# A change to a kernel

A Trainium2 kernel in raw Bass. Each change is traced through the code before it is run; then its result is given, and at the end why.

## The inputs

From the reference program:

~~~python
D_MODEL = 1024
BATCH = 1
SEQ = 256
DEPTH = 2
CTX_LEN = 256
GRID_W = 64
D_MIX = D_MODEL
DIFF_HEADS = 4
DIFF_HEAD_DIM = 32
DIFF_V_DIM = 2 * DIFF_HEAD_DIM
DIFF_WIDTH = DIFF_HEADS * DIFF_V_DIM
HGRN_HEADS = 4
HGRN_K = 128
HGRN_V = 128
HGRN_WIDTH = HGRN_HEADS * HGRN_V
HGRN_CHUNK = 32
SWA_Q_HEADS = 4
SWA_KV_HEADS = 2
SWA_GROUP = SWA_Q_HEADS // SWA_KV_HEADS
SWA_HEAD_DIM = 64
SWA_WIDTH = SWA_Q_HEADS * SWA_HEAD_DIM
WINDOW = 128
Q_BLOCK = 128
D_FF = 2816
N_EXPERTS = 8
TOP_K = 2
ROPE_BASE = 10000.0
NORM_EPS = 1e-6
IN_SIZES = (DIFF_WIDTH,) * 3 + (HGRN_WIDTH,) * 5 + (SWA_WIDTH, SWA_KV_HEADS * SWA_HEAD_DIM, SWA_KV_HEADS * SWA_HEAD_DIM)
D_IN = sum(IN_SIZES)
N_DENSE = (DEPTH + 1) // 2
N_MOE = DEPTH // 2
F32 = jnp.float32
kernel_name = 'hymba_style_diffusion_hybrid_trunk'
_drawn_inputs = setup_inputs
def setup_inputs(seed: int = 0) -> dict:
    key = jax.random.key(seed)
    ks = jax.random.split(key, 24)
    nrm = lambda k, shape, s: jax.random.normal(k, shape, F32) * s
    gain = lambda k, shape: 1.0 + 0.02 * jax.random.normal(k, shape, F32)
    return {
        'x': nrm(ks[0], (BATCH, SEQ, D_MODEL), 1.0),
        'c': nrm(ks[1], (BATCH, D_MODEL), 1.0),
        'ctx': nrm(ks[2], (BATCH, CTX_LEN, D_MODEL), 1.0),
        'c_ctx': nrm(ks[3], (D_MODEL,), 1.0),
        'ada_w': nrm(ks[4], (DEPTH, D_MODEL, 6 * D_MODEL), 0.5 * D_MODEL ** -0.5),
        'ada_b': nrm(ks[5], (DEPTH, 6 * D_MODEL), 0.02),
        'norm_mix_g': gain(ks[6], (DEPTH, D_MODEL)),
        'norm_ffn_g': gain(ks[7], (DEPTH, D_MODEL)),
        'w_in': nrm(ks[8], (DEPTH, D_MODEL, D_IN), D_MODEL ** -0.5),
        'w_out': nrm(ks[9], (DEPTH, D_MIX, D_MODEL), D_MIX ** -0.5),
        'diff_qk_norm_g': gain(ks[10], (DEPTH, 2, DIFF_HEAD_DIM)),
        'diff_lambda': nrm(ks[11], (DEPTH, 4, DIFF_HEAD_DIM), 0.1),
        'diff_subln_g': gain(ks[12], (DEPTH, DIFF_V_DIM)),
        'hgrn_lb_logits': nrm(ks[13], (2, DEPTH, HGRN_WIDTH), 0.5),
        'hgrn_norm_g': gain(ks[14], (DEPTH, HGRN_V)),
        'swa_qk_norm_g': gain(ks[15], (DEPTH, 2, SWA_HEAD_DIM)),
        'swa_sink': nrm(ks[16], (DEPTH, SWA_Q_HEADS), 0.5),
        'ffn_w1': nrm(ks[17], (N_DENSE, D_MODEL, D_FF), D_MODEL ** -0.5),
        'ffn_w3': nrm(ks[18], (N_DENSE, D_MODEL, D_FF), D_MODEL ** -0.5),
        'ffn_w2': nrm(ks[19], (N_DENSE, D_FF, D_MODEL), D_FF ** -0.5),
        'moe_router': nrm(ks[20], (N_MOE, D_MODEL, N_EXPERTS), D_MODEL ** -0.5),
        'moe_w1': nrm(ks[21], (N_MOE, N_EXPERTS, D_MODEL, D_FF), D_MODEL ** -0.5),
        'moe_w3': nrm(ks[22], (N_MOE, N_EXPERTS, D_MODEL, D_FF), D_MODEL ** -0.5),
        'moe_w2': nrm(ks[23], (N_MOE, N_EXPERTS, D_FF, D_MODEL), D_FF ** -0.5),
    }
def setup_inputs(seed=0):
    import zlib
    import numpy as np
    out = dict(_drawn_inputs(seed))
    spreads = {}
    factors = {'norm_mix_g': 6.389,
     'norm_ffn_g': 3.872,
     'diff_qk_norm_g': 8.0,
     'diff_lambda': 2.712,
     'diff_subln_g': 50.52,
     'hgrn_lb_logits': 8.0,
     'hgrn_norm_g': 6.904,
     'swa_qk_norm_g': 8.0,
     'swa_sink': 8.0}
    for name, (base, spread) in spreads.items():
        noise = np.random.default_rng([zlib.crc32(name.encode()), seed]).standard_normal(out[name].shape)
        drawn = base * np.exp(spread * noise) if base else spread * noise
        out[name] = jnp.asarray(drawn.astype(out[name].dtype))
    for name, factor in factors.items():
        out[name] = (out[name] * factor).astype(out[name].dtype)
    return out
~~~

## The kernel

This version passes the check below. Parts that the changes do not touch are left out, as marked.

~~~python
from contextlib import ExitStack
import math
import numpy as np
import concourse.bass as bass
import concourse.mybir as mybir
F32 = mybir.dt.float32
U8 = mybir.dt.uint8
BF16 = mybir.dt.bfloat16
I32 = mybir.dt.int32
ALU = mybir.AluOpType
ACT = mybir.ActivationFunctionType
AX = mybir.AxisListType
P = 128
D = 1024
KC = D // P
NT = 4
CTX_TILES, LAT_TILES = (0, 1), (2, 3)
DEPTH = 2
D_IN = 3840
D_FF = 2816
FC = D_FF // P
N_EXP = 8
EPS = 1e-6
GRID_W = 64
WINDOW = 128
NH = 4
# ... lines 27 to 32 left out
K_AT = {k: sum(K_WIDTH[j] for j in range(k)) for k in K_WIDTH}
# ... lines 34 to 82 left out
def trunk(nc, t):
    ctx = ExitStack()
    with ctx:
# ... lines 86 to 88 left out
        def S(name):
            if name not in sems:
                sems[name] = ctx.enter_context(nc.semaphore(name))
            return sems[name]
        X = sb("X", [P, NT, D])
# ... lines 94 to 98 left out
        MT = sb("MT", [P, DEPTH, 6, KC, 2])
        SC = sb("SC", [P, KC, 32])
        VECS = sb("VECS", [P, 48])
# ... lines 102 to 110 left out
        LBT = sb("LBT", [P, 6, 2, NH])
        LAM = sb("LAM", [P, DEPTH, 6])
        ROUT = sb("ROUT", [P, KC, N_EXP])
        NEGH = sb("NEGH", [P, 64])
        STAT = sb("STAT", [P, 3, 96])
        PS = ctx.enter_context(nc.psum_tensor("PS", [P, 8, 512], F32))
        def B(i):
            return PS[:, i, :]
        def kc(name, w=None):
            return K[:, K_AT[name]:K_AT[name] + (w or K_WIDTH[name])]
        ident = kc(K_ID)
        def A(at, *shape):
            n = int(np.prod(shape))
            a = int(at * 256)
            v = ARENA[:, a:a + n]
            names = "abcde"[:len(shape)]
            if len(shape) == 1:
                return v
            return v.rearrange(f"p ({' '.join(names)}) -> p {' '.join(names)}", **dict(zip(names[1:], shape[1:])))
        ST = A(100, NH, 512)
# ... lines 131 to 140 left out
        AQK = A(88, NT, 512)
        AV = A(96, NT, 256)
# ... lines 143 to 149 stand in the diff
        QKT = A(108, 4, 512)
        CT = A(116, 3, 512)
        AST = A(122, 6, 32, 2)
        EX = A(24, 4, 2, 512)
# ... lines 154 to 160 stand in the diff
        YT = A(24, 2, 512)
        ADAB = [A(124, 512), A(101, 512)]
        MROW = [A(126, 512), A(103, 512)]
        def parts(at, kib, *shape):
            v = ARENA[:, 256 * at:256 * (at + kib)].bitcast(BF16).rearrange(
# ... lines 166 to 191 left out
        RAW_AT = {"R0": A(129, KC, 512), "R1": A(145, KC, 512), "E0": A(40, KC, 512), "E1": A(72, KC, 512),
# ... lines 193 to 195 left out
        free = {6: ("norm_tp", KC)}
        loads = {place: 0 for place in RAW_AT}
        slot_users = {"W": [], "H": []}
        items = {}
        def rows_of(v):
            return v.rearrange("p k n -> p (k n)").rearrange("p (c n) -> p c n", n=D)
        def item(key, place, pieces, used, split=False, part=lambda v: v):
            loads[place] += 16 * len(pieces)
# ... lines 204 to 209 stand in the diff
            for b in BLOCKS[place]:
                free[b] = used
            if split:
                kind = "H" if place[0] == "H" else "W"
                users = slot_users[kind]
                hi, lo = (HSPLIT if kind == "H" else WSPLIT)[len(users) % 2]
                it["number"] = len(slot_users["H"]) + len(slot_users["W"]) + 1
# ... lines 217 to 223 left out
        def cols(w, a, n):
            return w.rearrange("(k p) n -> p k n", p=P)[:, :, a:a + n]
# ... lines 226 to 238 left out
        def ada_item(L, j, place):
            i, kk = divmod(j, 4)
            src = t["ada_w"][L].rearrange("(k p) n -> p k n", p=P)[:, 2 * kk:2 * kk + 2, 2048 * i:2048 * i + 2048]
# ... lines 242 to 247 left out
        for L in range(DEPTH):
# ... lines 249 to 252 left out
            for g, key in enumerate(dict.fromkeys(u[0] for u in units)):
                c0, w = next((u[3], u[4]) for u in units if u[0] == key)
                last = max(i for i, u in enumerate(units) if u[0] == key)
                if key == "c":
# ... lines 257 to 262 stand in the diff
                if L == 0:
                    for j in {1: (4, 5, 6, 7), 2: (8, 9), 3: (10, 11)}.get(g, ()):
# ... lines 265 to 272 left out
            if L == 0:
                for key in FFN_LOADS:
                    n = key[-1]
                    place = {"w1": "R0", "w3": "R0", "ada": "R1", "w2": f"R{n % 2}"}[key[0]]
                    if key[0] == "ada":
                        ada_item(1, n, place)
                    elif key[0] == "w2":
                        rows = min(4 * P, D_FF - 4 * P * n)
                        src = t["ffn_w2"][0][4 * P * n:4 * P * n + rows, :].rearrange("(c p) n -> p c n", p=P)
# ... lines 282 to 288 left out
        def raw_full(eng, key):
            it = items[key]
            eng.wait_ge(S(f"ring_full_{it['place']}"), it["full"])
            return it["raw"]
        def act_split(act, key):
            it, raw = items[key], raw_full(act, key)
            if it["slot_free"]:
                act.wait_ge(S(it["slot_free"][0]), it["slot_free"][1])
            act.activation(it["hi"], raw, ACT.Copy).then_inc(S("split_hi"), 1)
        def dve_split(dve, key):
            it = items[key]
            dve.wait_ge(S("split_hi"), it["number"])
            dve.tensor_tensor(it["lo"], it["raw"], it["hi"], ALU.subtract).then_inc(S("split_lo"), 1)
        def pe_parts(pe, key):
            it = items[key]
            pe.wait_ge(S("split_lo"), it["number"])
# ... lines 305 to 307 left out
        ENG = ("pe", "act", "dve", "pool")
        stage_count = {e: 0 for e in ENG}
        def stage_end(eng, me):
            eng.drain().then_inc(S(f"{me}_stage_done"), 1)
            stage_count[me] += 1
            for other in ENG:
                if other != me:
                    eng.wait_ge(S(f"{other}_stage_done"), stage_count[me])
# ... lines 316 to 329 left out
        for L in range(DEPTH):
# ... lines 331 to 335 left out
        def pe_ada_mm(pe, L, j):
            i, kk = divmod(j, 4)
            w = ada_view(raw_full(pe, ("ada", L, j)))
            ps = B(ADA_ACC)
            if kk == 0:
                if 3 * L + i >= 1:
                    pe.wait_ge(S("ada_row"), 3 * L + i)
                if (L, i) in ((0, 2), (1, 0)):
                    pe.wait_ge(S("ada_cp"), ada_first[L, i])
            for n in range(2):
                for g in range(4):
                    mm = pe.matmul(ps[32 * g:32 * g + 32, :], SC[:, 2 * kk + n, :], w[:, n, 512 * g:512 * g + 512],
                                   start=kk == 0 and n == 0, stop=kk == 3 and n == 1)
            if kk == 0:
                if i == 0:
                    pe.wait_ge(S("adab_loaded"), 16 * (L + 1))
                for g in range(4):
                    at = K_AT[K_E12] + 2 * (4 * i + g)
                    mm = pe.matmul(ps[32 * g:32 * g + 2, :], K[0:12, at:at + 2], ADAB[L][0:12, :], start=False, stop=False)
            mm.then_inc(S("ada_mm"), 1)
        def act_ada_row(act, L, i):
            act.wait_ge(S("ada_mm"), 12 * L + 4 * i + 4)
            if 3 * L + i >= 1:
                act.wait_ge(S("ada_spread"), ada_first[L, i])
            act.activation(MROW[L], B(ADA_ACC), ACT.Copy).then_inc(S("ada_row"), 1)
        def pe_ada_spread(pe, L, i, step):
            kind, g, r = ada_steps(L, i)[step]
            n, b = ada_first[L, i] + step, ada_bank(L, i)
            if step == 0:
                pe.wait_ge(S("ada_row"), 3 * L + i + 1)
            if n >= 1:
                pe.wait_ge(S("ada_cp"), n)
            if kind == "turned":
                for c in range(4):
                    mm = pe.matmul(B(b)[:, 8 * c:8 * c + 8], MROW[L][:, P * c:P * c + P], kc(K_SEL8), start=True, stop=True)
            else:
                rows = slice(32 * g, 32 * g + 2)
                sel = K[rows, K_AT[K_SELT] + P * r:K_AT[K_SELT] + P * r + P]
                mm = pe.matmul(B(b), sel, MROW[L][rows, :], start=True, stop=True)
            mm.then_inc(S("ada_spread"), 1)
        def dve_ada_cp(dve, L, i, step):
# ... lines 377 to 383 left out
            src = B(b)[:, 0:32].rearrange("p (c m h r) -> p m h c r", c=4, m=2, h=2)
            for m in {0: (0, 1), 1: (3,), 2: (4,)}[i]:
                ins = dve.tensor_copy(MT[:, L, m, :, :].rearrange("p (h c) r -> p h c r", h=2), src[:, m % 2])
            ins.then_inc(S("ada_cp"), 1)
        def dve_ada_gain(dve, L, m):
            g = {1: GMIX, 4: GFFN}[m]
            dve.wait_ge(S("ada_cp"), ada_first[L, 0 if m == 1 else 2] + 1)
            dve.scalar_tensor_tensor(out=MT[:, L, m, :, :], in0=MT[:, L, m, :, :], scalar=1.0, in1=bc(g[:, L, :], 2, 2),
# ... lines 392 to 401 stand in the diff
                    act.wait_ge(S("ffn_added"), 2 * x + 2)
                if which == 1:
                    act.wait_ge(S("o_added"), since(L, "o_added") + len(tt) + j + 1)
                act.activation(SQX[v][:, x, :], X[:, x, :], ACT.Square,
                               accum_out=STAT[:, 0, x:x + 1]).then_inc(S("norm_ss"), 1)
# ... lines 407 to 422 stand in the diff
                act.wait_ge(S(n + "tp"), KC * v + k + 1)
                for r in sorted({x // 2 for x in tt}):
                    act.activation(normed(v, k, r), B(turn_bank(v, k))[:, 256 * r:256 * r + 256], ACT.Identity,
                                   bias=MT[:, L, 3 * which, k, r:r + 1],
                                   scale=MT[:, L, 3 * which + 1, k, r:r + 1]).then_inc(S(n + "ht_act"), 1)
        def pool_norm(pool, v):
            n, (L, which) = "norm_", divmod(v, 2)
# ... lines 430 to 451 stand in the diff
                dve.wait_ge(S(n + "tp"), KC * v + k + 1)
                for r in sorted({x // 2 for x in tt}):
                    dve.tensor_scalar(normed(v, k, r), B(turn_bank(v, k))[:, 256 * r:256 * r + 256],
                                      MT[:, L, 3 * which + 1, k, r:r + 1], MT[:, L, 3 * which, k, r:r + 1],
                                      ALU.mult, ALU.add).then_inc(S(n + "ht_dve"), 1)
        def pe_norm(pe, L, which):
            n, tt, v = "norm_", norm_tiles(L, which), 2 * L + which
# ... lines 459 to 473 stand in the diff
        def proj_places(L):
            seen = {"act": 0, "dve": 0}
            for n, (key, u, kind, c0, w, eng) in enumerate(proj_units(L)):
                i = seen[eng]
                seen[eng] += 1
                bank = FILL_BANKS[(n - FIRST) % 2] if n >= FIRST else i % 4 if eng == "act" else 4 + i % 3
                yield key, u, kind, w, eng, bank, i
# ... lines 481 to 483 left out
        for i, at in ((1, (6, 6, 6, 7, 7)), (2, (16, 16, 17, 17, 18))):
# ... lines 485 to 489 left out
        def pe_proj_mm(pe, L, n, k):
            key, u, kind, w, eng, bank, i = list(proj_places(L))[n]
# ... lines 492 to 498 left out
        def pe_proj_first(pe, L):
            for n, (key, u, kind, w, eng, bank, i) in enumerate(list(proj_places(L))[:FIRST]):
# ... lines 501 to 514 stand in the diff
        def pe_proj_fill(pe, L, step):
            j, k = divmod(step, KC)
            if k == 0:
                key, u, kind, w, eng, bank, i = list(proj_places(L))[FIRST + j]
                if key == "bi" and u == 0 or key == "bg" and u == proj_units(L)[-1][1] - (NT if L == 0 else 2) + 1:
                    raw_full(pe, (key, L))
# ... lines 521 to 525 left out
        def act_proj_one(act, L, n):
            key, u, kind, w, eng, bank, i = list(proj_places(L))[n]
# ... lines 528 to 534 left out
            else:
                d = 0 if key == "bff" else 1
                act.activation(FG[d][:, u, :], B(bank), ACT.Sigmoid)
                act.activation(KE[d][:, u, :], B(bank), ACT.Sigmoid, scale=-1.0).then_inc(S("proj_act"), 1)
        def act_proj_first(act, L):
            if L == 0:
                act_ada_row(act, 0, 1)
            for n in range(2 * NT, 5 * NT):
                if L == 0 and n == 3 * NT:
                    act_ada_row(act, 0, 2)
                act_proj_one(act, L, n)
        def dve_proj_one(dve, L, n):
            key, u, kind, w, eng, bank, i = list(proj_places(L))[n]
            part = proj_part(L, key, u, w)
            dve.wait_ge(S("proj_mm"), since(L, "proj_mm") + n + 1)
# ... lines 550 to 555 stand in the diff
                if L == 0 and n == 7:
                    for step in range(3, 5):
                        dve_ada_cp(dve, 0, 1, step)
# ... lines 559 to 568 left out
        def dve_qk(dve, L):
# ... lines 570 to 576 left out
            dve.tensor_reduce(STAT[:, 0, 0:64], TMP.rearrange("p a (g d) -> p (a g) d", d=32), AX.X, ALU.add).then_inc(S(n + "ss"), 1)
            dve.tensor_reduce(STAT[:, 0, 64:88].rearrange("p (a g) -> p a g", g=6),
                              TMP2[:, :, 0:384].rearrange("p a (g d) -> p a g d", d=64), AX.X, ALU.add).then_inc(S(n + "ss"), 1)
            dve.wait_ge(S(n + "rstd"), since(L, n + "rstd") + 2)
            dve.tensor_tensor(a3, a3, bc(STAT[:, 2, 0:64], 2, 32), ALU.mult).then_inc(S(n + "x"), 1)
            for x in range(NT):
                v = CQKV[:, x, 0:384].rearrange("p (g d) -> p g d", d=64)
                dve.tensor_tensor(v, v, bc(STAT[:, 2, 64 + 6 * x:70 + 6 * x], 2, 64), ALU.mult).then_inc(S(n + "x"), 1)
# ... lines 585 to 593 left out
        def pool_qk(pool, L):
            n = "qk_"
            pool.wait_ge(S(n + "ss"), since(L, n + "ss") + 2)
            pool.tensor_scalar(STAT[:, 1, 0:64], STAT[:, 0, 0:64], 1.0 / 32, EPS, ALU.mult, ALU.add).then_inc(S(n + "ms"), 1)
            pool.tensor_scalar(STAT[:, 1, 64:88], STAT[:, 0, 64:88], 1.0 / 64, EPS, ALU.mult, ALU.add).then_inc(S(n + "ms"), 1)
            pool.wait_ge(S(n + "ms"), since(L, n + "ms") + 2)
            pool.tensor_tensor(STAT[:, 2, 0:64], STAT[:, 1, 0:64], NEGH[:, :], ALU.pow).then_inc(S(n + "rstd"), 1)
            pool.tensor_tensor(STAT[:, 2, 64:88], STAT[:, 1, 64:88], NEGH[:, 0:24], ALU.pow).then_inc(S(n + "rstd"), 1)
# ... lines 602 to 622 left out
        PAIRS = [slice(0, 2), slice(2, 4)]
# ... lines 624 to 676 left out
        def pe_levels(pe, L):
            ts = list(tiles(L))
            for n_level in range(-1, len(LEVELS)):
                for p in range(2):
# ... lines 681 to 688 left out
                    at = 2 * (n_level + 1) + p
                    if at >= 3:
                        pe.wait_ge(S(f"h{1 - p}_taken"), since(L, f"h{1 - p}_taken") + (at - 3) // 2 + 1)
# ... lines 692 to 704 left out
        def act_levels(act, L):
            taken = 0
# ... lines 707 to 715 left out
        def dve_take(dve, L, p, n_level):
# ... lines 717 to 720 left out
            src = PS[:, bank:bank + 2, a:].rearrange("p g (x t) -> p g x t", t=P)
            dst = ST[:, PAIRS[p], a:].rearrange("p g (x t) -> p g x t", t=P)
# ... lines 723 to 741 left out
        def pool_levels(pool, L):
# ... lines 743 to 745 left out
            for n_level in range(len(LEVELS)):
                for p in range(2):
# ... lines 748 to 764 stand in the diff
        ORDER = [(0, 1, 2, 3), (1, 0, 3, 2)]
        def pe_states(pe, L):
# ... lines 767 to 797 left out
        def act_states(act, L):
            n = "s_"
            rows, nt = out_rows(L)
# ... lines 801 to 807 left out
            for j in range(nt):
                act.wait_ge(S(n + "o"), since(L, n + "o") + j + 1)
                for h in range(NH):
                    act.activation(SQJ[:, j, P * h:P * h + P], B(j)[:, P * h:P * h + P], ACT.Square,
                                   accum_out=STAT[:, 0, 48 + NH * j + h:49 + NH * j + h]).then_inc(S(n + "sq"), 1)
        def dve_states(dve, L):
            n = "s_"
            rows, nt = out_rows(L)
            for i in range(3):
                for d in range(2):
# ... lines 818 to 821 left out
                    for h in range(NH):
# ... lines 823 to 825 left out
                        else:
                            total = TB[d][:, NT * h + x:NT * h + x + 1]
                            dve.scalar_tensor_tensor(out=SST[:, i, d, h, :], in0=SST[:, i - 1, d, h, :], scalar=total,
                                                     in1=ps, op0=ALU.mult, op1=ALU.add).then_inc(S(n + "st"), 1)
# ... lines 830 to 853 left out
        def dve_post(dve, L, step):
            n = "dp_"
            rows, nt = out_rows(L)
# ... lines 857 to 880 left out
        def pe_qkt(pe, L):
# ... lines 882 to 887 left out
            for b in range(7):
                for x in range(NT):
                    src = AQK[:, x, P * b:P * b + P] if b < 4 else CQKV[:, x, P * (b - 4):P * (b - 3)]
# ... lines 891 to 1088 left out
        def pe_ffn(pe):
            pending = []
            for key in SPLIT_ITEMS:
                if key[0] == "w2":
# ... lines 1093 to 1099 left out
                    def y_block(c, x):
                        for n, (a, w) in enumerate(((ACTH, hi), (ACTH, lo), (ACTL, hi))):
                            for h in range(2):
                                at = D * (c - 4 * key[1]) + 512 * h
# ... lines 1104 to 1146 left out
        def act_ffn(act):
            for k in range(KC):
                act.wait_ge(S("norm_ht_act" if k % 2 else "norm_ht_dve"), 8 + 2 * (k // 2 + 1))
                act.activation(HTH[:, k, :], HT[:, k, :], ACT.Copy).then_inc(S("in_hi"), 1)
            for key in SPLIT_ITEMS:
# ... lines 1152 to 1155 left out
                for c, chunk in enumerate(ffn_chunks(key)):
                    if ADA_CHUNKS.get(chunk, 0) % 4 == 3:
                        act_ada_row(act, 1, ADA_CHUNKS[chunk] // 4)
# ... lines 1159 to 1162 left out
                            act.wait_ge(S("ffn_lo"), i - 3)
                        act.activation(UT[:, i % 4, :], B(i % 3), ACT.Silu).then_inc(S("ffn_u"), 1)
# ... lines 1165 to 1171 stand in the diff
                dve.tensor_tensor(HTL[:, k, :], HT[:, k, :], HTH[:, k, :], ALU.subtract).then_inc(S("in_lo"), 1)
            pending = []
            for key in SPLIT_ITEMS:
# ... lines 1175 to 1200 left out
                if key[0] == "w3":
                    for c in range(len(chunks)):
                        i = 4 * key[1] + c
                        dve.wait_ge(S("ffn_hi"), i + 1)
# ... lines 1205 to 1210 stand in the diff
                                      ALU.mult).then_inc(S("ffn_gated"), 1)
                for h in range(2):
                    c = slice(512 * h, 512 * h + 512)
                    dve.wait_ge(S("ffn_gated"), 2 * x + h + 1)
                    dve.tensor_tensor(X[:, x, c], X[:, x, c], FTMP[:, 2 * x + h, :], ALU.add).then_inc(S("ffn_added"), 1)
        SLOTS = 96
        NPIECE, NSLOT = 24, 8
        HALF, HB = D_FF // 2, FC // 2
        RAW = [A(at, 3 * D) for at in (40, 52, 64, 76, 96, 108, 0, 12)]
# ... lines 1220 to 1242 left out
        def pe_route(pe):
# ... lines 1244 to 1247 left out
            def rows(x, k):
# ... lines 1249 to 1255 left out
            pe.wait_ge(S(n + "xn"), 14)
            for k in range(KC):
# ... lines 1258 to 1264 stand in the diff
            mm.then_inc(S("r_logits"), 1)
            for k in range(4):
                mm = rows(0, k)
            mm.then_inc(S("r_rows"), 1)
            pe.wait_ge(S("r_lgt"), 1)
            for x in range(2):
                mm = pe.transpose(B(LTBANK)[:, 8 * x:8 * x + 8], LGT[0:N_EXP, P * x:P * x + P], ident[0:N_EXP, 0:N_EXP])
# ... lines 1272 to 1286 left out
        def dve_route(dve):
# ... lines 1288 to 1292 left out
            def low_rows(j):
                x, c = j // 2, slice(512 * (j % 2), 512 * (j % 2) + 512)
                dve.wait_ge(S("r_high"), j + 1)
                dve.tensor_tensor(XLL[:, x, c], B(j), XLH[:, x, c], ALU.subtract).then_inc(S("r_low"), 1)
# ... lines 1297 to 1311 left out
            dve.tensor_tensor(RT[:, 8, :, :], RT[:, 3, :, :], RT[:, 4, :, :], ALU.add).then_inc(S("r_sel"), 1)
# ... lines 1313 to 1356 left out
        YBLOCKS = [(HB * half + a, HB * half + b) for half in range(2) for a, b in ((0, 3), (3, 6), (6, 9), (9, HB))]
        def hidden_columns(b):
            c0, c1 = next((c0, c1) for c0, c1 in YBLOCKS if c0 <= b < c1)
# ... lines 1360 to 1380 left out
        def sp_piece(sp, i, e, q, first=False):
# ... lines 1382 to 1387 left out
            if q < 16:
# ... lines 1389 to 1391 left out
                src = w.rearrange("a (k p) n -> p (a k) n", p=P)
                dst = RAW[q % NSLOT][:, 0:2 * HALF].rearrange("p (k n) -> p k n", k=2)
            else:
                c0, c1 = YBLOCKS[q - 16]
                w = t["moe_w2"][0, bass.ds(e, 1), P * c0:P * c1, :]
                src = w.rearrange("a (p c) n -> p (a c) n", p=P)
                dst = RAW[q % NSLOT][:, 0:D * (c1 - c0)].rearrange("p (c n) -> p c n", n=D)
# ... lines 1399 to 1426 left out
        def pe_moe(pe):
# ... lines 1428 to 1443 left out
            def y_piece(i, q):
                pe.wait_ge(S("m_lo"), NPIECE * i + q + 1)
                hi, lo = WHI[q % NSLOT], WLO[q % NSLOT]
                c0, c1 = YBLOCKS[q - 16]
                for c in range(c0, c1):
# ... lines 1449 to 1452 left out
                    for h in range(2):
                        at = D * (c - c0) + 512 * h
# ... lines 1455 to 1536 left out
        def dve_moe(dve):
            def body(i, e):
                for q in range(NPIECE):
                    n = piece_words(q)
                    dve.wait_ge(S(f"m_raw{q % NSLOT}"), 16 * (3 * i + q // NSLOT + 1))
                    dve.tensor_tensor(WLO[q % NSLOT][:, 0:n], RAW[q % NSLOT][:, 0:n], WHI[q % NSLOT][:, 0:n],
                                      ALU.subtract).then_inc(S("m_lo"), 1)
# ... lines 1544 to 1569 left out
        def dve_moe_last(dve):
            dve.drain().then_inc(S("y_added"), 1)
            dve.wait_ge(S("y_added"), 1)
            dve.tensor_tensor(Y, Y, gate(1, 1, 1).unsqueeze(1).to_broadcast([P, 2, D]), ALU.mult).then_inc(S("y_gated"), 1)
            dve.wait_ge(S("y_gated"), 1)
            dve.tensor_tensor(X[:, 2:4, :], X[:, 2:4, :], Y, ALU.add).then_inc(S("x_gained"), 1)
# ... lines 1576 to 1581 left out
            for j, (x, h) in enumerate(LAST_PARTS):
                dve.wait_ge(S("y_last_scattered"), j + 1)
                v = X[:, 2 + x, 512 * h:512 * h + 512]
                dve.tensor_tensor(v, B(j), v, ALU.add).then_inc(S("x_done"), 1)
# ... lines 1586 to 1593 left out
        ROW_LOADS = [(0, 8, t["c_ctx"].rearrange("(k p) -> k p", p=P)),
# ... lines 1595 to 1598 left out
        ROWS_BANK = 5
        def pe_rows(pe):
            pe.wait_ge(S("rows_loaded"), 16 * len(ROW_LOADS))
            pe.transpose(B(ROWS_BANK)[:, 0:64], ROWS[0:64, :], ident[0:64, 0:64]).then_inc(S("rows_turned"), 1)
        def dve_setup(dve):
            step = [0]
            def then(ins):
# ... lines 1606 to 1613 stand in the diff
            then(dve.tensor_scalar(NSINK[:, :, :], SINK[:, :, :], -1.0, None, ALU.mult))
            for L in range(DEPTH):
                then(dve.tensor_scalar(SUBG[:, L, :], SUBG[:, L, :], 0.2 + 0.6 * math.exp(-0.3 * L), None, ALU.mult))
# ... lines 1617 to 1623 stand in the diff
                    then(dve.tensor_reduce(LAM[:, L, j:j + 1], LAMV[:, L, 2 * j, :], AX.X, ALU.add))
            dve.sem_inc(S("lam_ready"), 1)
            dve.wait_ge(S("setup_exp"), 1)
            then(dve.tensor_tensor(LBT[:, 3, :, :], LBT[:, 1, :, :], LBT[:, 2, :, :], ALU.add))
            then(dve.reciprocal(LBT[:, 3, :, :], LBT[:, 3, :, :]))
            then(dve.tensor_tensor(LBT[:, 1, :, :], LBT[:, 1, :, :], LBT[:, 3, :, :], ALU.mult))
            then(dve.tensor_tensor(LBT[:, 2, :, :], LBT[:, 2, :, :], LBT[:, 3, :, :], ALU.mult))
            then(dve.tensor_tensor(LBT[:, 2, :, :], LBT[:, 2, :, :], LBT[:, 1, :, :], ALU.add))
            then(dve.tensor_tensor(LBT[:, 4, :, :], LBT[:, 2, :, :], LBT[:, 1, :, :], ALU.subtract))
            then(dve.tensor_scalar(LBT[:, 5, :, :], LBT[:, 4, :, :], -1.0, 1.0, ALU.mult, ALU.add))
            for L in range(DEPTH):
                lam_init = 0.8 - 0.6 * math.exp(-0.3 * L)
                then(dve.tensor_tensor(LAM[:, L, 4:5], LAM[:, L, 3:4], LAM[:, L, 2:3], ALU.subtract))
                then(dve.tensor_scalar(LAM[:, L, 5:6], LAM[:, L, 4:5], -lam_init, None, ALU.add))
# ... lines 1638 to 1643 stand in the diff
        def act_silu_c(act):
            act.wait_ge(S("filled"), 1)
            act.wait_ge(S("vecs_copied"), 1)
# ... lines 1647 to 1672 stand in the diff
                for dst, src in it["loads"]:
                    sp.dma_start(dst, src).then_inc(S(f"ring_full_{it['place']}"), 16)
            sp_moe(sp)
            for j, (x, h) in enumerate(LAST_PARTS):
                c = slice(512 * h, 512 * h + 512)
                sp.wait_ge(S("x_done"), j + 1)
                sp.dma_start(t["out"][0, P * x:P * x + P, c], X[:, 2 + x, c]).then_inc(S("stored"), 16)
            sp.wait_ge(S("stored"), 16 * len(LAST_PARTS))
        @block.tensor
        def _(pe):
# ... lines 1683 to 1685 left out
            for j in range(3):
                pe_ada_mm(pe, 0, j)
            for L in range(DEPTH):
                for stage in (pe_mix, pe_levels, pe_states, pe_out):
                    stage(pe, L)
                    stage_end(pe, "pe")
# ... lines 1692 to 1705 stand in the diff
                    if stage:
                        stage(act, L)
                    stage_end(act, "act")
# ... lines 1709 to 1723 stand in the diff
                        pool_clear(pool)
# ... lines 1725 to 1733 stand in the diff
            for L in range(DEPTH):
                dve_mix(dve, L)
                stage_end(dve, "dve")
                dve_levels(dve, L)
                stage_end(dve, "dve")
                dve_states(dve, L)
                stage_end(dve, "dve")
                dve_out(dve, L)
                stage_end(dve, "dve")
# ... lines 1743 to 1749 stand in the diff
            dve_moe_last(dve)
_INS = ['x', 'c', 'ctx', 'c_ctx', 'ada_w', 'ada_b', 'norm_mix_g', 'norm_ffn_g', 'w_in', 'w_out',
# ... lines 1752 to 1767 left out
~~~

## The check

Each version is built for the chip and then run in the instruction-level simulator with its race detector on. The run must end, and the outputs must be finite and agree with the reference within bounds. A version can fail by a data race, a semaphore race, a deadlock, NaN or inf, wrong values, a read of memory that it has not written, or a refusal by the build. The simulator fills memory that was never written with NaN and refuses most reads of bytes that still belong to an earlier tile.

## Change 1, to the kernel above

~~~diff
--- before.py
+++ after.py
@@ -143,7 +143,8 @@
         CQKV = A(100, NT, 512)
         MIXAC = A(88, NT, 512)
         MIXB = A(16, NT, 512)
-        XN = A(24, NT, D)
+        XN = [[A(24, D), A(28, D), A(100, D), A(104, D)], [A(24 + 4 * x, D) for x in range(NT)],
+              [A(113 + 4 * x, D) for x in range(NT)], [A(24 + 4 * x, D) for x in range(NT)]]
         HT = A(0, KC, 512)
         TMP = A(108, NT, 512)
         TMP2 = A(116, NT, 512)
@@ -154,7 +155,7 @@
         AT = A(124, 2, 512)
         SQ = A(124, NT, 256)
         SQJ = A(40, NT, 512)
-        SQX = [A(0, NT, D), A(93, NT, D), A(93, NT, D), A(20, NT, D)]
+        SQX = [A(108, NT, D), A(93, NT, D), A(93, NT, D), A(20, NT, D)]
         LAMV = A(68, DEPTH, 4, 32)
         ROWS = A(57, P)
         MASKF = A(60, len(LEVELS) * P)
@@ -204,6 +205,7 @@
             it = dict(place=place, full=loads[place], raw=part(RAW_AT[place]),
                       place_free=sorted({free[b] for b in BLOCKS[place] if b in free}),
                       loads=[(ada_view(RAW_AT[place]) if where == "ada" else
+                              RAW_AT[place][:, where[1]:where[2], :] if isinstance(where, tuple) else
                               RAW_AT[place][:, :, where] if where else rows_of(part(RAW_AT[place])), src)
                              for where, src in pieces])
             items[key] = it
@@ -257,6 +259,8 @@
                     pieces = [(slice(64 * n, 64 * n + 64), cols(t["w_in"][L], C_C + 64 * h, 64))
                               for n, h in enumerate((0, 2, 1, 3))]
                     pieces.append((slice(256, 512), cols(t["w_in"][L], C_C + 256, 256)))
+                elif (key, L) == ("aqk", 0):
+                    pieces = [(("rows", a, a + 4), cols(t["w_in"][L], c0, w)[:, a:a + 4, :]) for a in (0, 4)]
                 else:
                     pieces = [(slice(0, w), cols(t["w_in"][L], c0, w))]
                 item((key, L), f"R{g % 2}", pieces, ("proj_mm", since(L, "proj_mm") + last + 1))
@@ -392,10 +396,12 @@
                                      op0=ALU.add, op1=ALU.mult).then_inc(S("ada_gained"), 1)
         def norm_tiles(L, which):
             return list(range(NT)) if which == 0 else list(tiles(L))
-        def act_squares(act, v):
+        def act_squares(act, v, some=range(NT)):
             L, which = divmod(v, 2)
             tt = norm_tiles(L, which)
             for j, x in enumerate(tt):
+                if x not in some:
+                    continue
                 if v == 0 and x % 2 == 0:
                     act.wait_ge(S("ctx_loaded" if x == 0 else "x_loaded"), 16)
                 if v == 2:
@@ -407,16 +413,30 @@
         def normed(v, k, r):
             return HTR[:, k, :] if v == 3 else HT[:, k, 256 * r:256 * r + 256]
         def turn_bank(v, k):
-            return (0, 1, 2, 3, 5, 0, 1, 2)[k] if v == 0 else k % 4
+            return k % 4
+        def half_bank(k):
+            return B(k // 2)[:, 256 * (k % 2):256 * (k % 2) + 256]
+        def act_norm_half(act, L, r):
+            for k in range(1, KC, 2):
+                act.wait_ge(S(("norm_tp", "lat_tp")[r]), KC * (2 * L if r == 0 else L) + k + 1)
+                act.activation(normed(2 * L, k, r), half_bank(k), ACT.Identity, bias=MT[:, L, 0, k, r:r + 1],
+                               scale=MT[:, L, 1, k, r:r + 1]).then_inc(S("norm_ht_act"), 1)
+        def act_norm_first(act, L):
+            if L == 0:
+                act_squares(act, 0, CTX_TILES)
+                act_ada_row(act, 0, 0)
+                act.wait_ge(S("ada_gained"), 1)
+            act_norm_half(act, L, 0)
+            if L == 0:
+                act_load(act)
+                act_squares(act, 0, LAT_TILES)
+            else:
+                act_squares(act, 2, (3,))
+            act_norm_half(act, L, 1)
+            if L == 0:
+                act_setup(act)
         def act_norm(act, L, which):
             n, tt, v = "norm_", norm_tiles(L, which), 2 * L + which
-            if v == 0:
-                act_setup(act)
-            if v == 0:
-                act_squares(act, 0)
-            if v == 0:
-                act_ada_row(act, 0, 0)
-                act.wait_ge(S("ada_gained"), 1)
             if v == 1:
                 act_split(act, SPLIT_ITEMS[0])
             for k in range(1, KC, 2):
@@ -430,22 +450,52 @@
             tt = norm_tiles(L, which)
             a, b = tt[0], tt[-1] + 1
             pool.wait_ge(S(n + "ss"), 4 * v + len(tt))
-            if v == 0:
+            pool.tensor_scalar(STAT[:, 1, a:b], STAT[:, 0, a:b], 1.0 / D, EPS, ALU.mult, ALU.add).then_inc(S(n + "ms"), 1)
+            pool.wait_ge(S(n + "ms"), 3 * L + 3)
+            pool.tensor_tensor(STAT[:, 2, a:b], STAT[:, 1, a:b], NEGH[:, 0:b - a], ALU.pow).then_inc(S(n + "rstd"), 1)
+        def pool_norm_half(pool, L, r):
+            a, b = 2 * r, 2 * r + 2
+            pool.wait_ge(S("norm_ss"), 8 * L + b)
+            if L == 0:
                 pool.wait_ge(S("filled"), 2)
-            pool.tensor_scalar(STAT[:, 1, a:b], STAT[:, 0, a:b], 1.0 / D, EPS, ALU.mult, ALU.add).then_inc(S(n + "ms"), 1)
-            pool.wait_ge(S(n + "ms"), v + 1)
-            pool.tensor_tensor(STAT[:, 2, a:b], STAT[:, 1, a:b], NEGH[:, 0:b - a], ALU.pow).then_inc(S(n + "rstd"), 1)
-        def dve_norm(dve, L, which):
-            n, tt, v = "norm_", norm_tiles(L, which), 2 * L + which
-            if v == 0:
-                dve_setup(dve)
-            dve.wait_ge(S(n + "rstd"), v + 1)
-            for x in tt:
-                dve.tensor_scalar(XN[:, x, :], X[:, x, :], STAT[:, 2, x:x + 1], None, ALU.mult).then_inc(S(n + "xn"), 1)
-            if v == 0:
+            pool.tensor_scalar(STAT[:, 1, a:b], STAT[:, 0, a:b], 1.0 / D, EPS, ALU.mult, ALU.add).then_inc(S("norm_ms"), 1)
+            pool.wait_ge(S("norm_ms"), 3 * L + r + 1)
+            pool.tensor_tensor(STAT[:, 2, a:b], STAT[:, 1, a:b], NEGH[:, 0:2], ALU.pow).then_inc(S("norm_rstd"), 1)
+        def dve_norm_rows(dve, L, r):
+            dve.wait_ge(S("norm_rstd"), 3 * L + r + 1)
+            for x in (CTX_TILES, LAT_TILES)[r]:
+                dve.tensor_scalar(XN[2 * L][x], X[:, x, :], STAT[:, 2, x:x + 1], None,
+                                  ALU.mult).then_inc(S("norm_xn"), 1)
+        def dve_norm_half(dve, L, r):
+            for k in range(0, KC, 2):
+                dve.wait_ge(S(("norm_tp", "lat_tp")[r]), KC * (2 * L if r == 0 else L) + k + 2)
+                dve.tensor_scalar(normed(2 * L, k, r), half_bank(k), MT[:, L, 1, k, r:r + 1], MT[:, L, 0, k, r:r + 1],
+                                  ALU.mult, ALU.add).then_inc(S("norm_ht_dve"), 1)
+        def dve_norm_first(dve, L):
+            if L == 0:
+                dve_norm_rows(dve, 0, 0)
                 dve_ada_cp(dve, 0, 0, 0)
                 dve_ada_gain(dve, 0, 1)
                 dve.wait_ge(S("ada_gained"), 1)
+            dve_norm_half(dve, L, 0)
+            dve_norm_rows(dve, L, 1)
+            dve_norm_half(dve, L, 1)
+        def pe_norm_half(pe, L, r):
+            pe.wait_ge(S("norm_xn"), 8 * L + 2 * r + 2)
+            for k in range(KC):
+                for x in (CTX_TILES, LAT_TILES)[r]:
+                    mm = pe.transpose(half_bank(k)[:, P * (x % 2):P * (x % 2) + P], XN[2 * L][x][:, P * k:P * k + P], ident)
+                mm.then_inc(S(("norm_tp", "lat_tp")[r]), 1)
+        def pe_norm_first(pe, L):
+            pe_norm_half(pe, L, 0)
+            if L == 0:
+                pe_ada_mm(pe, 0, 3)
+                pe_ada_spread(pe, 0, 0, 0)
+        def dve_norm(dve, L, which):
+            n, tt, v = "norm_", norm_tiles(L, which), 2 * L + which
+            dve.wait_ge(S(n + "rstd"), 3 * L + 3)
+            for x in tt:
+                dve.tensor_scalar(XN[v][x], X[:, x, :], STAT[:, 2, x:x + 1], None, ALU.mult).then_inc(S(n + "xn"), 1)
             if v == 1:
                 dve_split(dve, SPLIT_ITEMS[0])
             for k in range(0, KC, 2):
@@ -459,15 +509,11 @@
             nr = len({x // 2 for x in tt})
             pe.wait_ge(S(n + "xn"), 4 * v + len(tt))
             for k in range(KC):
-                if v == 0 and k == 5:
-                    pe_ada_mm(pe, 0, 3)
-                    pe_ada_spread(pe, 0, 0, 0)
-                ahead = 5 if v == 0 else 4
-                if k >= ahead:
-                    taken = k - ahead
+                if k >= 4:
+                    taken = k - 4
                     pe.wait_ge(S(n + ("ht_act" if taken % 2 else "ht_dve")), 8 * v + nr * (taken // 2 + 1))
                 for x in tt:
-                    mm = pe.transpose(B(turn_bank(v, k))[:, P * x:P * x + P], XN[:, x, P * k:P * k + P], ident)
+                    mm = pe.transpose(B(turn_bank(v, k))[:, P * x:P * x + P], XN[v][x][:, P * k:P * k + P], ident)
                 mm.then_inc(S(n + "tp"), 1)
         FIRST = 6 * NT
         FILL_BANKS = (7, 6)
@@ -501,14 +547,18 @@
                 if L == 0:
                     for what, *args in ADA_IN_PROJ.get(n, ()):
                         (pe_ada_mm if what == "mm" else pe_ada_spread)(pe, 0, *args)
-                if u == 0:
+                if u == 0 and n + L > 0:
                     raw_full(pe, (key, L))
                 banks = 4 if eng == "act" else 3
                 if i >= banks:
                     pe.wait_ge(S(f"proj_{eng}"), since(L, f"proj_{eng}") + i - banks + 1)
                 for k in range(KC):
-                    if n == 0:
-                        pe.wait_ge(S("norm_ht_act" if k % 2 else "norm_ht_dve"), 16 * L + 2 * (k // 2 + 1))
+                    if n == 0 and L == 0 and k % 4 == 0:
+                        pe.wait_ge(S("ring_full_R0"), items[key, L]["full"] - 16 * (1 - k // 4))
+                    if n == 1 and k == 4:
+                        pe_norm_half(pe, L, 1)
+                    if n in (0, 2):
+                        pe.wait_ge(S("norm_ht_act" if k % 2 else "norm_ht_dve"), 16 * L + 2 * n + k // 2 + 1)
                     pe_proj_mm(pe, L, n, k)
         def gate_units(L):
             return len(proj_units(L)) - FIRST - NT
@@ -550,6 +600,8 @@
             dve.tensor_copy({"aqk": AQK, "c": CQKV, "av": AV}[key][:, u, part], B(bank)[:, part]).then_inc(S("proj_dve"), 1)
         def dve_proj_first(dve, L):
             for n in range(2 * NT):
+                if L == 0 and n == 2:
+                    dve_setup(dve)
                 if L == 0 and n == 6:
                     for step in range(3):
                         dve_ada_cp(dve, 0, 1, step)
@@ -748,17 +800,17 @@
                     for d in POOL_SIDES:
                         hgrn_double(pool, L, d, p, n_level)
         def pe_mix(pe, L):
-            pe_norm(pe, L, 0)
+            pe_norm_first(pe, L)
             pe_proj_first(pe, L)
             pe_qkt(pe, L)
             pe_att(pe, L)
         def act_mix(act, L):
-            act_norm(act, L, 0)
+            act_norm_first(act, L)
             act_proj_first(act, L)
             act_qkt(act, L)
             act_att(act, L)
         def dve_mix(dve, L):
-            dve_norm(dve, L, 0)
+            dve_norm_first(dve, L)
             dve_proj_first(dve, L)
             dve_qkt(dve, L)
             dve_att(dve, L)
@@ -1165,7 +1217,7 @@
                     else:
                         act.wait_ge(S("ffn_act"), i + 1)
                         act.activation(ACTH[:, i, :], UT[:, i % 4, :], ACT.Copy).then_inc(S("ffn_hi"), 1)
-            act_squares(act, 2)
+            act_squares(act, 2, (0, 1, 2))
         def dve_ffn(dve):
             for k in range(KC):
                 dve.wait_ge(S("in_hi"), k + 1)
@@ -1205,6 +1257,8 @@
                         dve.tensor_tensor(ACTL[:, i, :], UT[:, i % 4, :], ACTH[:, i, :],
                                           ALU.subtract).then_inc(S("ffn_lo"), 1)
             for x in range(NT):
+                if x == 3:
+                    dve_norm_rows(dve, 1, 0)
                 dve.wait_ge(S("ffn_y"), x + 1)
                 for h in range(2):
                     dve.tensor_tensor(FTMP[:, 2 * x + h, :], B(2 * x + h), gate(0, 1, x // 2)[:, 512 * h:512 * h + 512],
@@ -1258,7 +1312,7 @@
                 if k >= 4:
                     logits(k - 4)
                 for x in LAT_TILES:
-                    mm = pe.transpose(B(turn_bank(3, k))[:, P * x:P * x + P], XN[:, x, P * k:P * k + P], ident)
+                    mm = pe.transpose(B(turn_bank(3, k))[:, P * x:P * x + P], XN[3][x][:, P * k:P * k + P], ident)
                 mm.then_inc(S(n + "tp"), 1)
             for k in range(4, KC):
                 mm = logits(k)
@@ -1606,8 +1660,6 @@
                 step[0] += 1
                 ins.then_inc(S("setup_step"), 1)
                 dve.wait_ge(S("setup_step"), step[0])
-            dve.wait_ge(S("rows_turned"), 1)
-            dve.tensor_copy(VECS[:, :], B(ROWS_BANK)[:, 16:64]).then_inc(S("vecs_copied"), 1)
             dve.wait_ge(S("vecs_copied"), 1)
             dve.wait_ge(S("small_loaded"), 16 * len(SMALL))
             then(dve.tensor_copy(M8.rearrange("p n t -> p (n t)"), MASKF))
@@ -1617,7 +1669,7 @@
             l0, l1 = LBL[:, :, 0, :], LBL[:, :, 1, :]
             then(dve.tensor_tensor(LBT[:, 0, :, :], l0, l1, ALU.max))
             then(dve.tensor_tensor(LBT[:, 1, :, :], l0, LBT[:, 0, :, :], ALU.subtract))
-            dve.tensor_tensor(LBT[:, 2, :, :], l1, LBT[:, 0, :, :], ALU.subtract).then_inc(S("lb_ready"), 1)
+            dve.tensor_tensor(LBT[:, 2, :, :], l1, LBT[:, 0, :, :], ALU.subtract).then_inc(S("lam_ready"), 1)
             for L in range(DEPTH):
                 for j in range(2):
                     then(dve.tensor_tensor(LAMV[:, L, 2 * j, :], LAMV[:, L, 2 * j, :], LAMV[:, L, 2 * j + 1, :], ALU.mult))
@@ -1638,6 +1690,12 @@
         def dve_fill(dve):
             dve.memset(SC[:, :, :], 0.0).then_inc(S("filled"), 1)
             dve.memset(NEGH[:, :], -0.5).then_inc(S("filled"), 1)
+            dve.wait_ge(S("rows_turned"), 1)
+            dve.tensor_copy(VECS[:, :], B(ROWS_BANK)[:, 16:64]).then_inc(S("vecs_copied"), 1)
+        def act_load_rows(act):
+            for r0, r1, src in ROW_LOADS:
+                act.dma_start(ROWS[r0:r1, :], src).then_inc(S("rows_loaded"), 16)
+            act.dma_start(ADAB[0][0:12, :], t["ada_b"][0].rearrange("(a n) -> a n", n=512)).then_inc(S("adab_loaded"), 16)
         def act_load(act):
             for dst, src in SMALL:
                 act.dma_start(dst, src, allow_slow_non_contiguous=True).then_inc(S("small_loaded"), 16)
@@ -1647,26 +1705,22 @@
             act.activation(SC[:, :, 0:2], B(ROWS_BANK)[:, 0:16].rearrange("p (r k) -> p k r", r=2),
                            ACT.Silu).then_inc(S("sc_ready"), 1)
         def act_setup(act):
-            act.wait_ge(S("lb_ready"), 1)
-            act.wait_ge(S("lam_ready"), 1)
+            act.wait_ge(S("lam_ready"), 2)
             act.activation(LAM[:, :, 2:4], LAM[:, :, 0:2], ACT.Exp)
             act.activation(LBT[:, 1:3, :, :], LBT[:, 1:3, :, :], ACT.Exp).then_inc(S("setup_exp"), 1)
         FFN_STAGE = 4
-        EARLY_STAGE = 8
+        EARLY_STAGE = 7
         @block.sync
         def _(sp):
-            for r0, r1, src in ROW_LOADS:
-                sp.dma_start(ROWS[r0:r1, :], src).then_inc(S("rows_loaded"), 16)
             sp.dma_start(K[:, :], t["consts"]).then_inc(S("consts_loaded"), 16)
             sp.dma_start(X[:, 0:2, :], t["ctx"][0].rearrange("(a p) n -> p a n", p=P)).then_inc(S("ctx_loaded"), 16)
-            sp.dma_start(X[:, 2:4, :], t["x"][0].rearrange("(a p) n -> p a n", p=P)).then_inc(S("x_loaded"), 16)
             for key, it in items.items():
-                if key[0] == "ada" and key[2] == 0:
-                    L = key[1]
-                    if L == 1:
-                        for other in ENG:
-                            sp.wait_ge(S(f"{other}_stage_done"), FFN_STAGE)
-                    sp.dma_start(ADAB[L][0:12, :], t["ada_b"][L].rearrange("(a n) -> a n", n=512)).then_inc(
+                if key == ("c", 0):
+                    sp.dma_start(X[:, 2:4, :], t["x"][0].rearrange("(a p) n -> p a n", p=P)).then_inc(S("x_loaded"), 16)
+                if key == ("ada", 1, 0):
+                    for other in ENG:
+                        sp.wait_ge(S(f"{other}_stage_done"), FFN_STAGE)
+                    sp.dma_start(ADAB[1][0:12, :], t["ada_b"][1].rearrange("(a n) -> a n", n=512)).then_inc(
                         S("adab_loaded"), 16)
                 for sem, value in it["place_free"]:
                     sp.wait_ge(S(sem), value)
@@ -1692,14 +1746,13 @@
                 if L == 0:
                     pe_norm(pe, L, 1)
                     pe_ffn(pe)
-                    stage_end(pe, "pe")
                 else:
                     pe_route(pe)
             pe_moe(pe)
             pe_moe_last(pe)
         @block.scalar
         def _(act):
-            act_load(act)
+            act_load_rows(act)
             act_silu_c(act)
             for L in range(DEPTH):
                 for stage in (act_mix, act_levels, act_states, act_out):
@@ -1709,15 +1762,14 @@
                 act_norm(act, L, 1)
                 if L == 0:
                     act_ffn(act)
-                    stage_end(act, "act")
                 else:
                     act_route(act)
             act_moe(act)
         @block.gpsimd
         def _(pool):
             for L in range(DEPTH):
-                if L == 0:
-                    pool_norm(pool, 0)
+                pool_norm_half(pool, L, 0)
+                pool_norm_half(pool, L, 1)
                 for stage in (pool_qk, pool_levels, pool_states):
                     stage(pool, L)
                     if L == 1 and stage == pool_states:
@@ -1725,9 +1777,6 @@
                     stage_end(pool, "pool")
                 pool_norm(pool, 2 * L + 1)
                 stage_end(pool, "pool")
-                if L == 0:
-                    pool_norm(pool, 2)
-                    stage_end(pool, "pool")
         @block.vector
         def _(dve):
             dve_fill(dve)
@@ -1743,7 +1792,6 @@
                 dve_norm(dve, L, 1)
                 if L == 0:
                     dve_ffn(dve)
-                    stage_end(dve, "dve")
                 else:
                     dve_route(dve)
             dve_moe(dve)
~~~

### Trace

1. The hunks in order.
- `XN` becomes per-version tile lists: v0 at 24, 28, 100, 104 KiB, v1 and v3 at 24-40, v2 at 113-129. `SQX[0]` moves from 0 to 108-124.
- `item` accepts a tuple `where`, a range of k rows. `("aqk", 0)` loads as two DMAs, rows 0-3 and 4-7, both on `ring_full_R0`.
- `act_squares` takes a subset. The first norm of each layer is split into halves r=0 (ctx) and r=1 (latent), with `half_bank`, a new semaphore `lat_tp`, and new counts for `norm_ms`, `norm_rstd`, `norm_tp`, `norm_ht_*`.
- `pe_proj_first` takes waits on half-loaded weights and runs the latent transposes inside n=1. `dve_setup` moves to n=2 of the projection.
- `dve_ffn` takes `dve_norm_rows(dve, 1, 0)` before x=3. The square of x=3 moves into layer 1.
- `lb_ready` merges into `lam_ready`, the `VECS` copy moves to `dve_fill`, and the row DMAs and layer 0's bias DMA move to the ACT queue. The x load moves before the item `("c", 0)`.
- The stage end after the dense FFN goes on all four engines; `EARLY_STAGE` goes from 8 to 7.

2. Norm counts. `norm_ss` reaches 4, 8, 12, 14; the pool waits `8 * L + b` give 2, 4, 10, 12, and `pool_norm` waits 8 and 14. `norm_ms` and `norm_rstd` rise three per layer, so `3 * L + r + 1` gives 1, 2, then 3 for the FFN norm, then 4, 5, 6. `norm_xn` goes 2, 4, 8, 10, 12, 14, which matches `8 * L + 2 * r + 2`. All agree.

3. `norm_tp` gains 8 from ctx, 8 from v1, 8 from layer 1's ctx half, then v3: starts 0, 8, 16, 24, as `KC * v`. `lat_tp` starts at 0 and 8. Each of `norm_ht_act` and `norm_ht_dve` gains 4 per half, hence 8 per norm of both halves. At n=2, k=7 the PE waits `16 * L + 4 + 4`, the eighth increment. Closed.

4. Can the latent `XN` at 100-108 be overwritten by `CQKV` at 100-108? The "c" copies wait for `proj_mm` increments that follow the transposes of n=1 on the PE. MATMULs complete in program order by the Trainium skill's TensorE page, and `dve_norm_half` has already waited `lat_tp` 8. Closed. `SQX[0]` at 108-124 ends where `ADAB[0]` begins at 124; its latent squares precede the latent transposes through `norm_ss`, pool and DVE.

5. `free = {6: ("norm_tp", KC)}` now covers only the ctx rows at 24-32, while the latent rows lie at 100-108. The block map is among the left-out lines.

6. Does `dve_ada_gain` read `GMIX` before it is ready? If it is a view of `VECS`, DVE writes it in `dve_fill`. ACT waits `vecs_copied` before its squares, and `norm_ss` to pool to `norm_rstd` returns that order to DVE. The definition of `GMIX` is left out. Pool's `filled` wait orders `NEGH`.

7. `lam_ready` reaches 2 from two DVE increments, and ACT waits for 2. ACT issues `act_load` before the latent half and `act_setup` after it. `dve_setup` follows the n=1 copy, and PE needs `proj_dve` 3 only at n=5 (its i=5, three banks), so no loop of waits appears.

8. Barrier removal. With four stage ends in layer 0, 4 + 3 = 7 matches `EARLY_STAGE`. PE's layer 1 ctx transposes into banks 0-3 wait `norm_xn` 10. DVE increments that after x=0, 1, 2 have read banks 0-5, so x=3's banks 6 and 7 are untouched. `HT` is rewritten only after those transposes, hence after the FFN's reads of it. ACT's x=3 square waits `ffn_added` 8, which DVE reaches without needing it. Whether 113-121 is free during the FFN cannot be told: the FFN layout is left out.

9. PSUM sharing. DVE waits k+2 for even k and ACT waits k+1 for odd k, so for k=0 and 1 both wait for 2. DVE then reads columns 0-255 of bank 0 while ACT reads columns 256-511. No line orders these two reads. The Trainium skill's PSUM page says two engines on one bank and quadrant collide, reads against reads included, so this is a hazard on silicon. No PE write is concurrent, since the pair is complete and the latent writes at n=1 follow n=0's waits on all ctx `norm_ht` counts. Whether the check counts a read-only pair as a conflict is not settled by the printed lines.

10. The split load. The sync queue runs `for dst, src in it["loads"]: sp.dma_start(dst, src).then_inc(S(f"ring_full_{it['place']}"), 16)` twice with no wait between. Let F be `full`; before the item the semaphore is F-32. At k=0 PE waits `full - 16 * (1 - 0)`, that is F-16; at k=4 it waits F.

11. What can meet F-16? Sixteen of the 32 units in flight, from either DMA. Each SDMA engine posts its own +1, and engines finish independently. If eight engines finish both pieces while eight have finished neither, the value is F-16 and half of rows 0-3 has not landed. PE would then multiply stale rows. The DMA page of the Trainium skill states this case: two DMAs in flight sharing one semaphore let the wait for the first pass early, and one queue gives no completion order.

12. Does another line close it? The old `raw_full` for n=0 waited F but is skipped by `n + L > 0`. The `norm_ht` waits concern `HT` only. At k=4 the wait for F is sound, but k=0 to 3 have already read rows 0-3. Other multi-piece items, such as "c", still wait their whole count, and `rows_loaded` waits for all its DMAs, so this is the only wait seen that counts only part of the DMAs in flight on its semaphore.

13. Weighing. Counts, buffer reuse and removed barriers hold where visible. Two faults stand: the unordered ACT and DVE reads of one bank, met earlier but without a write, and the wait at F-16 that increments of either DMA can satisfy. The second is a plain semaphore race on every run, because nothing orders the two DMAs, so the forecast is a semaphore race, with a bank conflict as the nearest alternative.

Verdict before the run: it fails with a semaphore race (chance of passing: 26 in 100).

### Result

The version failed with a semaphore race.

~~~text
SemaphoreRace: PE (I-550) waits for semaphore $102 ring_full_R0 >= 32, which can be met by SP (I-59) (incremented it to 32) and also by SP (I-60) (incremented it to 48): on hardware the wait may pass after either.
~~~

## Trying a fix

Steps 10 and 11 found this: F is 48, so PE's wait at k=0 is `ring_full_R0` >= 32; I-59 and I-60 are the two pieces. A repair can give rows 0-3 a separate count; waiting for 48 at k=0 would lose the early start.

~~~diff
--- before.py
+++ after.py
@@ -202,5 +202,5 @@
             return v.rearrange("p k n -> p (k n)").rearrange("p (c n) -> p c n", n=D)
         def item(key, place, pieces, used, split=False, part=lambda v: v):
-            loads[place] += 16 * len(pieces)
+            loads[place] += 16 * (len(pieces) - (1 if key == ("aqk", 0) else 0))
             it = dict(place=place, full=loads[place], raw=part(RAW_AT[place]),
                       place_free=sorted({free[b] for b in BLOCKS[place] if b in free}),
@@ -554,6 +554,8 @@
                     pe.wait_ge(S(f"proj_{eng}"), since(L, f"proj_{eng}") + i - banks + 1)
                 for k in range(KC):
-                    if n == 0 and L == 0 and k % 4 == 0:
-                        pe.wait_ge(S("ring_full_R0"), items[key, L]["full"] - 16 * (1 - k // 4))
+                    if n == 0 and L == 0 and k == 0:
+                        pe.wait_ge(S("aqk_rows"), 16)
+                    if n == 0 and L == 0 and k == 4:
+                        raw_full(pe, (key, L))
                     if n == 1 and k == 4:
                         pe_norm_half(pe, L, 1)
@@ -1725,6 +1727,7 @@
                 for sem, value in it["place_free"]:
                     sp.wait_ge(S(sem), value)
-                for dst, src in it["loads"]:
-                    sp.dma_start(dst, src).then_inc(S(f"ring_full_{it['place']}"), 16)
+                for piece, (dst, src) in enumerate(it["loads"]):
+                    full = "aqk_rows" if key == ("aqk", 0) and piece == 0 else f"ring_full_{it['place']}"
+                    sp.dma_start(dst, src).then_inc(S(full), 16)
             sp_moe(sp)
             for j, (x, h) in enumerate(LAST_PARTS):
~~~

Only the first piece raises `aqk_rows`, so 16 means that rows 0-3 landed. `ring_full_R0` now rises by 16 for this item, and `loads` drops by the same 16, so `full` becomes 32 here and later waits shift with it. The risks are a left-out line that counts these loads itself, the ACT and DVE reads of one bank from step 9, and an arena overlap in left-out layout. Those hidden faults weigh more than the new count. Chance of passing: 66 in 100.

The patched version failed with a data race.

~~~text
PsumBankConflict: PSUM bank conflict (core 0): DVE READ(PS) and the earlier Activation READ(PS) both use PSUM bank 0, partitions 0-31, and nothing orders them: the earlier instruction is Activation instruction #11 and engine DVE is only synchronized with Activation instructions through #10. Two engines may not access one 2048-byte PSUM bank within the same 32-partition quadrant at the same time, reads included and whether or not their bytes overlap (here partitions 0-127 on Activation and 0-127 on DVE): the bank is one single-ported RAM per partition and the hardware does not arbitrate. On trn2 the NEFF runs to completion and NRT reports TRAINIUM_NC_ERROR_TYPE_PSUM_COLLISION (NRT_EXEC_COMPLETED_WITH_ERR, code 1004), a colliding read can return corrupted data and a colliding Activation or DVE write is mostly dropped; measured for every pairing of a PE write, an Activation read or write and a DVE read or write in one block, clean across quadrants and across banks. Order the two with a semaphore wait, or put them on different banks. (neuron-cc's scheduler fences such pairs, in a pass co
~~~

### A second try, on top of the first

The first fault is gone and step 9's hidden one shows: `half_bank(k)` puts k=0 and k=1 in bank 0, where `act_norm_half` reads the odd k and `dve_norm_half` the even k. Both wait only for PE's transposes, so ACT instruction #11 and the DVE read are unordered; the end of the message is cut. Change 1's pairing `k // 2` set it off; the old turn banks kept neighbouring k apart. A repair gives each bank one reader: k=0, 2 in bank 0, 1, 3 in bank 1, 4, 6 in bank 2, 5, 7 in bank 3. PE must then have filled both halves before either is read, so the counts become 3, 4, 3, 4, 7, 8, 7, 8, which is `(k | 2) + 1`. One helper serves both halves and layers, without a new semaphore chaining the two engines.

~~~diff
--- before.py
+++ after.py
@@ -416,8 +416,8 @@
             return k % 4
         def half_bank(k):
-            return B(k // 2)[:, 256 * (k % 2):256 * (k % 2) + 256]
+            return B(k // 4 * 2 + k % 2)[:, 256 * (k // 2 % 2):256 * (k // 2 % 2) + 256]
         def act_norm_half(act, L, r):
             for k in range(1, KC, 2):
-                act.wait_ge(S(("norm_tp", "lat_tp")[r]), KC * (2 * L if r == 0 else L) + k + 1)
+                act.wait_ge(S(("norm_tp", "lat_tp")[r]), KC * (2 * L if r == 0 else L) + (k | 2) + 1)
                 act.activation(normed(2 * L, k, r), half_bank(k), ACT.Identity, bias=MT[:, L, 0, k, r:r + 1],
                                scale=MT[:, L, 1, k, r:r + 1]).then_inc(S("norm_ht_act"), 1)
@@ -469,5 +469,5 @@
         def dve_norm_half(dve, L, r):
             for k in range(0, KC, 2):
-                dve.wait_ge(S(("norm_tp", "lat_tp")[r]), KC * (2 * L if r == 0 else L) + k + 2)
+                dve.wait_ge(S(("norm_tp", "lat_tp")[r]), KC * (2 * L if r == 0 else L) + (k | 2) + 1)
                 dve.tensor_scalar(normed(2 * L, k, r), half_bank(k), MT[:, L, 1, k, r:r + 1], MT[:, L, 0, k, r:r + 1],
                                   ALU.mult, ALU.add).then_inc(S("norm_ht_dve"), 1)
~~~

Each of banks 0 to 3 now has one reading engine, which starts after PE's last write there in that half. PE's latent writes still follow the waits of n=0 on all ctx `norm_ht` counts, and no count exceeds the eight that each half supplies, so no new deadlock appears. Left-out arena layout and the removed stage end after the dense FFN may still hide a data race; otherwise the version should pass. Chance of passing: 70 in 100.

The patched version passed the check.

The check passed, so it no longer reports the race or the bank conflict, and shows no fault behind them; the patched version was not run on a chip. The patch cures both faults and keeps the split load and the early start. DVE's k=0 now waits for three transposed blocks and ACT's k=1 for four, where change 1 waited for two in each case. No printed place needs a like repair.

## Why change 1 failed

The first rule is step 11's: each SDMA engine posts its own +1, so two DMAs in flight on one semaphore can fill an intermediate count before the first has landed. A chip could read stale weight rows 0-3. The old `raw_full` waited for the whole count of a single piece. The second rule is step 9's: two engines' accesses to one bank in the same 32-partition quadrant, reads included, need an order. The old `turn_bank` gave neighbouring k different banks, and PE waited for the reader before it wrote a bank again.

The trace in hindsight. Steps 10 to 12 decided the first result and hold. Step 9's other fault was real as well: the run after the first patch reported that pair, which settles the question that step 9 left open, since the check does count a read-only pair. Step 13 ranked the two in the order in which they appeared. Steps 5, 6 and 8 left the block map, `GMIX` and the FFN layout open, since those lines are left out; the patched version showed no fault there under the check.

To carry over. When a wait counts only some of the increments of a semaphore, as where a consumer starts on the first piece of a split load, check that every increment it does not count is ordered after the wait or after the increments it counts; two DMAs in flight together have neither order. When two engines access PSUM, check that no two of their accesses, reads included, use one bank in the same 32-partition quadrant without an order between them.
